# A change to a kernel

A Trainium2 kernel in Tile. Each change is traced through the code before it is run; then its result is given, and at the end why.

## The inputs

From the reference program:

~~~python
D_MODEL = 1024
BATCH = 1
SEQ = 2048
DEPTH = 1
DEC_BATCH = 8
DEC_SEQ = 4
PAST_LEN = 16384
PAGE_SIZE = 128
N_BRANCH = 4
BRANCH_W = D_MODEL // 2
CONV_W = 4
EPS = 1e-6
SSD_HEADDIM = 64
SSD_HEADS = BRANCH_W // SSD_HEADDIM
SSD_GROUPS = 2
SSD_RPG = SSD_HEADS // SSD_GROUPS
SSD_STATE = 64
SSD_CONV_CH = BRANCH_W + 2 * SSD_GROUPS * SSD_STATE
SSD_CHUNK = 128
S5_GROUP = 16
S5_GROUPS = BRANCH_W // S5_GROUP
S5_STATE = 64
ML_HEADS = 4
ML_HEADDIM = BRANCH_W // ML_HEADS
ML_CHUNK = 128
HG_HEADS = 4
HG_HEADDIM = BRANCH_W // HG_HEADS
HG_CHUNK = 64
IN_SPLITS = (BRANCH_W, SSD_CONV_CH, SSD_HEADS,
             BRANCH_W, BRANCH_W,
             BRANCH_W, BRANCH_W, BRANCH_W, ML_HEADS, ML_HEADS,
             BRANCH_W, BRANCH_W, BRANCH_W, BRANCH_W,
             N_BRANCH * D_MODEL)
D_IN = sum(IN_SPLITS)
kernel_name = "hybrid_ssd_s5_mlstm_hgrn2_decode_step"
F32 = jnp.float32
_first_inputs = setup_inputs
_narrow_inputs = setup_inputs
~~~

The reference program's inputs, by name, type and shape:

~~~text
x_prompt: float32 [1, 2048, 1024]
x_sample: float32 [8, 4, 1024]
state_ssd_conv: float32 [1, 8, 3, 768]
state_ssd: float32 [1, 8, 8, 64, 64]
state_s5_re: float32 [1, 8, 32, 64]
state_s5_im: float32 [1, 8, 32, 64]
state_mlstm_conv: float32 [1, 8, 3, 512]
state_mlstm_C: float32 [1, 8, 4, 128, 128]
state_mlstm_n: float32 [1, 8, 4, 128]
state_mlstm_m: float32 [1, 8, 4]
state_hgrn: float32 [1, 8, 4, 128, 128]
norm_w: float32 [1, 1024]
w_in: float32 [1, 1024, 10000]
ssd_conv_w: float32 [1, 4, 768]
ssd_conv_b: float32 [1, 768]
ssd_dt_bias: float32 [1, 8]
ssd_A_log: float32 [1, 8]
ssd_D: float32 [1, 8]
ssd_norm_w: float32 [1, 512]
s5_A_re: float32 [1, 32, 64]
s5_A_im: float32 [1, 32, 64]
s5_B_re: float32 [1, 32, 64, 16]
s5_B_im: float32 [1, 32, 64, 16]
s5_C_re: float32 [1, 32, 16, 64]
s5_C_im: float32 [1, 32, 16, 64]
s5_D: float32 [1, 512]
s5_log_dt: float32 [1, 32]
s5_glu_w: float32 [1, 512, 512]
ml_conv_w: float32 [1, 4, 512]
ml_conv_b: float32 [1, 512]
ml_wq: float32 [1, 4, 128, 128]
ml_wk: float32 [1, 4, 128, 128]
ml_wv: float32 [1, 4, 128, 128]
ml_i_bias: float32 [1, 4]
ml_f_bias: float32 [1, 4]
ml_norm_w: float32 [1, 512]
ml_skip: float32 [1, 512]
hg_lb_logits: float32 [1, 512]
hg_norm_w: float32 [1, 512]
w_branch: float32 [1, 4, 512, 1024]
w_out: float32 [1, 1024, 1024]
final_norm_w: float32 [1024]
~~~

## The kernel

This version passes the check below. Parts that the changes do not touch are left out, as marked.

~~~python
import math
from contextlib import ExitStack
import numpy as np
import concourse.bass as bass
import concourse.tile as tile
from concourse import mybir
F = mybir.dt.float32
FR = mybir.dt.float32r
BF = mybir.dt.bfloat16
I32 = mybir.dt.int32
AF = mybir.ActivationFunctionType
OP = mybir.AluOpType
AX = mybir.AxisListType
PSUM = bass.MemoryType.PSUM
P = 128
NTOK = 2048
NS = 32
NB = 4
TB = 512
TX = TB + NS
RW = 3 + TB + 56
EPS = 1e-6
KT = 8
WIDX = dict(xbc=0, u=6, gate=10, cx=14, cz=18, co=22, df=26, di=30, dq=34, dg=38, merge=42)
CV = dict(nw=0, scw=8, scb=32, mcw=38, mcb=54, snw=58, mnw=62, msk=66, hnw=70, hlb=74)
NCV = 78
RVD = dict(b=0, alog=16, D=24)
NRV = 32
CO = dict(ident=0, tri=136, lvl=264, tris=648, ustrs=680, mbt=712, msb=968, mrow=976)
NCO = 984
class K:
    def __init__(self, tc, ctx, ins, outs, nblocks=NB, parts="ABCD"):
        self.tc, self.nc, self.ctx = tc, tc.nc, ctx
        self.i, self.o = ins, outs
        self.nblocks = nblocks
        self.parts = parts
        self.wcount = 0
    def pool(self, name, bufs, **kw):
        return self.ctx.enter_context(self.tc.tile_pool(name=name, bufs=bufs, **kw))
    def setup(self):
# ... lines 41 to 53 left out
        self.cst = cp.tile([P, NCO], F, name="cst")
        self.cv = cp.tile([P, NCV], F, name="cv")
        self.rv = cp.tile([P, NRV], F, name="rv")
        self.dq = getattr(nc, DQ)
        c = self.cst
        self.ident = c[:, 0:128]
# ... lines 60 to 66 left out
        self.ones = cp.tile([P, P], F, name="ones")
        nc.vector.memset(self.ones, 1.0)
    def late_consts(self):
        nc = self.nc
        nc.sync.dma_start(self.cst[:, 136:], self.i["cst"][:, 136:])
        nc.sync.dma_start(self.cv, self.i["cvec"])
        nc.sync.dma_start(self.rv, self.i["rvec"].partition_broadcast(P))
    def cvec(self, name, j, n=1):
        o = CV[name] + j
        return self.cv[:, o:o + n]
    def rsqrt(self, v, tag, m=P):
        nc = self.nc
        y = self.sp.tile([P, 5], F, tag=tag + "_y", name=tag + "_y", bufs=2)[:m, :v.shape[1]]
        t = self.sp.tile([P, 5], F, tag=tag + "_t", name=tag + "_t", bufs=2)[:m, :v.shape[1]]
        v = v[:m]
        nc.vector.tensor_scalar(t.bitcast(I32), v.bitcast(I32), 1, None, op0=OP.logical_shift_right)
        nc.vector.tensor_scalar(y.bitcast(I32), t.bitcast(I32), -1, 0x5F3759DF, op0=OP.mult, op1=OP.add)
        for _ in range(3):
            nc.vector.tensor_tensor(t, y, y, op=OP.mult)
            nc.vector.scalar_tensor_tensor(t, t, -0.5, v, op0=OP.mult, op1=OP.mult)
            nc.vector.scalar_tensor_tensor(y, t, 1.5, y, op0=OP.add, op1=OP.mult)
        return y
    def role(self, tag, name):
        return self.mp.tile([P, 645], F, tag="r" + tag, name=name, bufs=ROLES[tag])
    def psum(self, shape, name, dense=False):
        pool = self.pp if dense else self.pm
        t = pool.tile([P, 512], F, tag="pj" if dense else "mx", name=name)
        return t
    def wtile(self, src, width=1024):
# ... lines 96 to 98 left out
        raw = self.wp.tile([P, WW], F, tag="wraw", name=f"wraw{n}", bufs=WRB)[:, :width]
        nc.sync.dma_start(raw, src)
        hi = self.wp.tile([P, WW], FR, tag="whi", name=f"whi{n}", bufs=WHB)[:, :width]
        nc.scalar.copy(hi, raw)
        lo = self.wp.tile([P, WW], FR, tag="wlo", name=f"wlo{n}", bufs=WHB)[:, :width]
# ... lines 104 to 108 left out
    def slices(self, nb):
        return [(0, 272), (272, 272)] if nb == 0 else [(0, 512)]
    def chunks(self, nb):
        r = [(c, c * 128, 128) for c in range(4)]
        return r + [(4, 512, NS)] if nb == 0 else r
    def proj_cm(self, nb, widx, evac, name):
        nc = self.nc
        hi, lo = self.wtile(self.i["win"][widx])
        hi = hi.rearrange("p (k m) -> p k m", k=KT)
        lo = lo.rearrange("p (k m) -> p k m", k=KT)
        for (o, n) in self.slices(nb):
            ps = self.psum(None, f"pj_{name}_{nb}_{o}", True)[:, :n]
            for k in range(KT):
                nc.tensor.matmul(ps, hi[:, k], self.xhi[k][:, o:o + n], start=(k == 0), stop=False)
                nc.tensor.matmul(ps, hi[:, k], self.xlo[k][:, o:o + n], start=False, stop=False)
                nc.tensor.matmul(ps, lo[:, k], self.xhi[k][:, o:o + n], start=False, stop=(k == KT - 1))
            evac(ps, o, n)
    def proj_tm(self, nb, src, evac, name, width=256):
        nc = self.nc
        w = []
        for half in range(2):
            hi, lo = self.wtile(src[half], 4 * width)
            w.append((hi.rearrange("p (k m) -> p k m", k=4), lo.rearrange("p (k m) -> p k m", k=4)))
        for (c, o, m), ps in self.token_major(nb, w, self.xhi, self.xlo, f"pt_{name}_{nb}", width):
            evac(ps, c, m)
# ... lines 134 to 147 left out
    def x_stats(self, nb):
        nc = self.nc
        ss = self.sp.tile([P, 5], F, tag="xss", name=f"xss{nb}", bufs=2)
        for c in range(4):
            xt = self.tm.tile([P, 1280], F, tag="tm", name=f"xt{nb}_{c}", bufs=TMB)[:, :1024]
            nc.sync.dma_start(xt, self.i["x"][nb * TB + c * P:nb * TB + (c + 1) * P, :])
            nc.scalar.activation(xt, xt, AF.Square, accum_out=ss[:, c:c + 1])
        v = self.sp.tile([P, 5], F, tag="xv", name=f"xv{nb}", bufs=2)
        nc.vector.tensor_scalar(v[:, :4], ss[:, :4], 1.0 / 1024, EPS, op0=OP.mult, op1=OP.add)
        self.xrs = self.rsqrt(v[:, :4], "xr")
    def first_x(self):
# ... lines 159 to 161 left out
        for (c, o, m) in self.chunks(0):
            if c < 4:
                xt = self.tm.tile([P, 1280], F, tag="tm", name=f"xt0_{c}", bufs=TMB)[:, :1024]
            else:
                xt = self.wp.tile([P, WW], FR, tag="wlo", name="xt0_s", bufs=WHB).bitcast(F)[:, :1024]
# ... lines 167 to 170 left out
        new = lambda n: [self.xp.tile([P, TX], FR, tag=f"{n}{k}", name=f"{n}0_{k}") for k in range(KT)]
        self.xhi, self.xlo = new("xhi"), new("xlo")
        for (c, o, m) in self.chunks(0):
            xt = xts[c][:m]
            ss = self.sp.tile([P, 5], F, tag="xss", name=f"xss0_{c}", bufs=2)
            junk = self.wp.tile([P, WW], FR, tag="whi", name=f"xsq0_{c}", bufs=WHB).bitcast(F)[:m, :1024]
            nc.scalar.activation(junk, xt, AF.Square, accum_out=ss[:m, 0:1])
            v = self.sp.tile([P, 5], F, tag="xv", name=f"xv0_{c}", bufs=2)
# ... lines 179 to 191 left out
    def load_x(self, nb):
        nc = self.nc
        rs = self.xrs
        rb = self.cm.tile([P, TX], F, tag="cm", name=f"rb{nb}", bufs=CMB)
# ... lines 196 to 201 left out
        for k in range(KT):
            xr = self.cm.tile([P, TX], F, tag="t2", name=f"xr{nb}_{k}", bufs=T2B)[:, :TB]
            nc.sync.dma_start(xr, self.i["xT"][:, k, (nb - 1) * TB:nb * TB])
            hi = self.xp.tile([P, TX], FR, tag=f"xhi{k}", name=f"xhi{nb}_{k}")
            lo = self.xp.tile([P, TX], FR, tag=f"xlo{k}", name=f"xlo{nb}_{k}")
# ... lines 207 to 212 left out
    def small_gates(self, nb):
        nc = self.nc
        ncc = 5 if nb == 0 else 4
        G = self.G
        gt = self.cm.tile([P, TX], F, tag="t2", name=f"gt{nb}", bufs=T2B)
# ... lines 218 to 230 left out
        self.dt = self.sp.tile([P, 5, 8], F, tag="dt", name=f"dt{nb}", bufs=2)
# ... lines 232 to 237 left out
    def merge(self, nb, i, m, o, n, w, th):
        nc = self.nc
        gh, gl = w
        pg = self.psum(None, f"pg_{nb}_{i}_{m}_{o}", True)[:, :n]
        for k in range(KT):
            nc.tensor.matmul(pg, gh[:, k], self.xhi[k][:, o:o + n], start=(k == 0), stop=False)
            nc.tensor.matmul(pg, gh[:, k], self.xlo[k][:, o:o + n], start=False, stop=False)
            nc.tensor.matmul(pg, gl[:, k], self.xhi[k][:, o:o + n], start=False, stop=(k == KT - 1))
        nc.scalar.activation(th, pg, AF.Tanh, scale=0.5)
    def merge_w(self, i, m):
        gh, gl = self.wtile(self.i["win"][WIDX["merge"] + i * 8 + m])
        return gh.rearrange("p (k m) -> p k m", k=KT), gl.rearrange("p (k m) -> p k m", k=KT)
    def merge_first(self, nb, i):
        self.acc = []
        for m in range(8):
            self.acc.append(self.xp.tile([P, TX], F, tag=f"acc{m}", name=f"acc{nb}_{m}"))
            w = self.merge_w(i, m)
            for (o, n) in self.slices(nb):
                self.merge(nb, i, m, o, n, w, self.acc[m][:, o:o + n])
            yield
    def gates(self, nb, i, first, last):
        nc = self.nc
        if last:
            self.mhi = [self.cm.tile([P, TX], F, tag="cm", name=f"mhi{nb}_{m}", bufs=CMB).bitcast(FR) for m in range(8)]
# ... lines 262 to 264 left out
        for m in range(8):
# ... lines 266 to 271 left out
            for (o, n) in self.slices(nb):
                a = self.acc[m][:, o:o + n]
                if not first:
                    th = self.cm.tile([P, TX], F, tag="t2", name=f"gth_{nb}_{i}_{m}_{o}", bufs=T2B)[:, :n]
# ... lines 276 to 293 left out
    def out(self, nb):
# ... lines 295 to 297 left out
        ss = self.sp.tile([P, 4, 5], F, tag="oss", name=f"oss{nb}", bufs=1)
# ... lines 299 to 303 left out
        for nq in range(4):
            r = self.tm.tile([P, 5, 256], F, tag="tm", name=f"res{nb}_{nq}", bufs=TMB)
            cs = slice(nq * 256, (nq + 1) * 256)
            if end and nq % 2 == 0:
                fnw = self.cm.tile([P, TX], F, tag="cm", name=f"fnw{nb}_{nq}", bufs=CMB)[:, :512]
# ... lines 309 to 317 left out
            for (c, o, m), ps in self.token_major(nb, w, self.mhi, self.mlo, f"po_{nb}_{nq}", 256, ks):
                nc.vector.tensor_tensor(r[:m, c], r[:m, c], ps, op=OP.add)
                junk = self.sp.tile([P, 256], BF, tag="osq", name=f"osq{nb}_{nq}_{c}", bufs=1)[:m]
# ... lines 321 to 330 left out
        v = self.sp.tile([P, 5], F, tag="ov", name=f"ov{nb}", bufs=1)
        v2 = self.sp.tile([P, 5], F, tag="ov2", name=f"ov2{nb}", bufs=1)
# ... lines 333 to 337 left out
        fnw = self.wp.tile([P, WW], F, tag="wraw", name=f"fnw{nb}", bufs=WRB)[:, :1024]
# ... lines 339 to 347 left out
    def out_end(self, nb, nq, c, m, ss, res, fw):
# ... lines 349 to 354 left out
        elif nq == 3 and c in (1, 3, 4):
            lo = c - 1 if c < 4 else 4
            v = self.sp.tile([P, 5], F, tag="ov", name=f"ov{nb}_{c}", bufs=1)[:, :c + 1 - lo]
# ... lines 358 to 373 left out
    def new_y(self, nb, i, j):
        hi = self.yp.tile([P, TX], FR, tag="yh", name=f"yh{nb}_{i}_{j}", bufs=YB)
        lo = self.yp.tile([P, TX], FR, tag="yl", name=f"yl{nb}_{i}_{j}", bufs=YB)
        self.y.setdefault(i, ([], []))
        self.y[i][0].append(hi)
        self.y[i][1].append(lo)
        return hi, lo
    def conv_tile(self, nb, widx, halo, hin, hout, w, b, name, dst=None):
        nc = self.nc
        raw = self.cm.tile([P, RW], F, tag="raw", name=f"raw_{name}_{nb}", bufs=2)
# ... lines 384 to 389 left out
        def evac(ps, o, n):
            n1 = min(n, TB - o)
            nc.scalar.copy(raw[:, 3 + o:3 + o + n1], ps[:, :n1])
            if n1 < n:
                nc.scalar.copy(rs[:, :, 3:7], ps[:, n1:n].rearrange("p (b t) -> p b t", b=8))
        self.proj_cm(nb, widx, evac, name)
        nc.gpsimd.tensor_copy(halo, raw[:, TB:TB + 3])
        acc = self.cm.tile([P, TX], F, tag="cm", name=f"cv_{name}_{nb}", bufs=CMB)
# ... lines 398 to 405 left out
        T = TX if nb == 0 else TB
        th = self.cm.tile([P, TX], F, tag="t2", name=f"th_{name}_{nb}", bufs=T2B)
# ... lines 408 to 413 left out
    def ssd_setup(self):
        nc, cp = self.nc, self.cp
        self.ssd_halo = cp.tile([P, 6, 3], F, name="ssd_halo")
        self.ssd_hin = cp.tile([P, 6, 8, 3], F, name="ssd_hin")
        nc.sync.dma_start(self.ssd_hin, self.i["ssd_conv"])
        self.ssd_hout = self.ssd_hin
        self.ssd_h = cp.tile([P, 256], F, name="ssd_h")
        nc.vector.memset(self.ssd_h, 0.0)
        self.negA = cp.tile([P, 8], F, name="negA")
        nc.scalar.activation(self.negA, self.rv[:, 16:24], AF.Exp)
        nc.vector.tensor_scalar(self.negA, self.negA, -1.0, None, op0=OP.mult)
        self.Dh = cp.tile([P, 8], F, name="Dh")
        nc.vector.tensor_scalar(self.Dh, self.rv[:, 24:32], 0.5, None, op0=OP.mult)
    def ssd_inproj(self, nb):
        nc = self.nc
        self.xbc = []
        T = TX if nb == 0 else TB
        for j in range(6):
            dst = None
            if j == 5:
                self.CTm = [self.cm.tile([P, TX], F, tag="cm", name=f"CT{nb}_{g}", bufs=CMB) for g in range(2)]
# ... lines 435 to 442 left out
    def ssd_z(self, nb):
        nc = self.nc
        self.zs = []
        self.G = G = self.sp.tile([P, 5, 16], F, tag="G", name=f"G{nb}", bufs=2)
        if nb == 0:
            nc.vector.memset(G, 0.0)
        for q in range(2):
            zt = self.tm.tile([P, 5, 256], F, tag="tm", name=f"zs{nb}_{q}", bufs=TMB)
            def evac(ps, c, m, zt=zt, b=slice(8 * q, 8 * q + 8)):
                nc.scalar.activation(zt[:m, c], ps[:, :256], AF.Tanh, scale=0.5)
                nc.vector.scalar_tensor_tensor(zt[:m, c], zt[:m, c], 1.0, ps[:, :256], op0=OP.add, op1=OP.mult)
                nc.vector.tensor_tensor(G[:m, c, b], ps[:, 256:264], self.rv[:m, b], op=OP.add)
# ... lines 455 to 459 left out
    def ssd_core(self, nb, c, m):
# ... lines 461 to 465 left out
        D = [self.cm.tile([P, TX], F, tag="cm", name=f"D{nm}_{g}", bufs=CMB)[:m, :4 * m] for g in range(2)]
# ... lines 467 to 474 left out
        BT, CT = self.xbc[4][:, o:o + m], [t[:, o:o + m] for t in self.CTm]
# ... lines 476 to 478 left out
        Bt = self.mp.tile([P, P], F, tag="ssdB", name=f"Bt{nm}", bufs=2)[:m]
# ... lines 480 to 495 left out
    def ssd_intra(self, nb, c, m, D, xdt):
        nc = self.nc
        yi = self.psum(None, f"yi{nb}_{c}")[:m]
        for h in range(8):
            hs = slice(h * 64, (h + 1) * 64)
            nc.tensor.matmul(yi[:, hs], D[h // 4][:, h % 4], xdt[:, hs], start=True, stop=True)
        return yi
# ... lines 503 to 516 left out
    def ssd_y(self, nb, c, m, yi, yo, xs):
# ... lines 518 to 528 left out
        v = self.sp.tile([P, 5], F, tag="yv", name=f"yv{nm}", bufs=2)
# ... lines 530 to 534 left out
    def ssd_mix(self, nb):
        nc = self.nc
        ncc = 5 if nb == 0 else 4
        self.a_all = self.sp.tile([P, 5, 8], F, tag="a_all", name=f"a_all{nb}", bufs=1)
        self.dtq = self.sp.tile([P, 5, 8], F, tag="dtq", name=f"dtq{nb}", bufs=1)
# ... lines 540 to 543 left out
        self.ea = self.sp.tile([P, 5, 8], F, tag="ea", name=f"ea{nb}", bufs=1)
        self.nac = self.sp.tile([P, 5, 8], F, tag="nac", name=f"nac{nb}", bufs=1)
        dec = self.sp.tile([P, 4, 4], F, tag="dec", name=f"dec{nb}", bufs=1)
        self.arow = [self.dp.tile([32, P], F, tag="arow", name=f"arow{nb}", bufs=2)]
        rows = self.cm.tile([P, TX], F, tag="t2", name=f"ssdr{nb}", bufs=T2B)
# ... lines 549 to 559 left out
        self.dte = self.sp.tile([P, 5, 8], F, tag="dte", name=f"dte{nb}", bufs=1)
# ... lines 561 to 563 left out
        if nb == 0:
            self.arow.append(self.dp.tile([8, NS], F, name="arows"))
            nc.tensor.matmul(pe[:NS, 64:72], self.tris, self.a_all[:NS, 4], start=True, stop=True)
            nc.scalar.activation(self.ea[:NS, 4], pe[:NS, 64:72], AF.Exp)
            nc.vector.tensor_scalar(self.nac[:NS, 4], pe[:NS, 64:72], -1.0, None, op0=OP.mult)
            nc.tensor.transpose(pe[:8, 256:256 + NS], self.nac[:NS, 4], self.ident[:NS, :NS])
            nc.scalar.mul(rows[:8, P:P + NS], pe[:8, 256:256 + NS], -1.0)
            self.dq.dma_start(self.arow[1], rows[:8, P:P + NS])
        self.yss = self.sp.tile([P, 2, 5], F, tag="yss", name=f"yss{nb}", bufs=1)
# ... lines 573 to 583 left out
        for j in range(4):
# ... lines 585 to 587 left out
            for c in range(4):
                nc.tensor.transpose(pt[:, c * P:(c + 1) * P], yt[:, c], self.ident)
            self.split(hi[:, :TB], lo[:, :TB], pt, self.cvec("snw", j))
            if nb == 0:
                pt = self.psum(None, f"ypts{nb}_{j}")
                nc.tensor.transpose(pt[:, :NS], yt[:NS, 4], self.ident[:NS, :NS])
                self.split(hi[:, TB:], lo[:, TB:], pt[:, :NS], self.cvec("snw", j))
    def finish(self, nb, i):
        T = TX if nb == 0 else TB
        ts, scale = self.yt[i]
        for j, t in enumerate(ts):
            hi, lo = self.new_y(nb, i, j)
            self.split(hi[:, :T], lo[:, :T], t[:, :T], scale)
    def split(self, hi, lo, src, scale):
        nc = self.nc
        nc.scalar.mul(hi, src, scale)
        nc.vector.scalar_tensor_tensor(lo, src, scale, hi.bitcast(F), op0=OP.mult, op1=OP.subtract)
    def ssd_sample(self, nb):
        nc = self.nc
        a = self.a_all[:NS, 4]
        hh = [self.yp.tile([P, TX], F, tag="yh" if u < 2 else "yl", name=f"ssd_h0{u}", bufs=YB)[:, :512]
# ... lines 609 to 612 left out
        tmp = self.cm.tile([P, TX], F, tag="t2", name="ssd_tmp", bufs=T2B)
# ... lines 614 to 622 left out
        for g in range(2):
            gs = slice(g * 64, (g + 1) * 64)
            nc.scalar.activation(dec[gs], pe[gs, 64:128].rearrange("p (b h) -> p b h", b=8)[:, :, 4 * g:4 * g + 4], AF.Exp)
        D, xdt, xs, xde, Bt, CT = self.ssd_core(nb, 4, NS)
# ... lines 627 to 631 left out
        for u in range(2):
            Bm.append(self.role("f", f"Bm{u}")[:NS, :512].rearrange("p (h t) -> p h t", h=4))
            nc.vector.tensor_tensor(Bm[u], Bt.unsqueeze(1).to_broadcast([NS, 4, P]),
                                    self.msb[:, 4 * u:4 * u + 4].unsqueeze(2).to_broadcast([NS, 4, P]), op=OP.mult)
        yo = self.psum(None, "yos")[:NS]
        for g in range(2):
            gs = slice(g * 64, (g + 1) * 64)
            cs = slice(g * 256, (g + 1) * 256)
            for b in range(8):
                nc.tensor.matmul(yo[:, cs], Cm[:, g, b], hh[b // 2][:, b % 2], start=(b == 0), stop=(b == 7))
# ... lines 642 to 645 left out
        for b2 in range(4):
            st = self.psum(None, f"sts{b2}").rearrange("p (b n) -> p b n", b=2)
            for b in range(2):
                for g in range(2):
                    gs = slice(g * 64, (g + 1) * 64)
                    nc.tensor.matmul(st[gs, b], Bm[b2 // 2][:, (b2 % 2) * 2 + b, gs], xde[:, g * 256:(g + 1) * 256],
                                     start=True, stop=True)
# ... lines 653 to 656 left out
    def ssd_final(self):
        nc = self.nc
        h = self.role("b", "ssdhf")[:, :256]
        nc.vector.tensor_scalar(h, self.ssd_h, 2.0, None, op0=OP.mult)
        nc.sync.dma_start(self.o["p_ssd"], h)
        nc.sync.dma_start(self.o["p_ssd_conv"], self.ssd_halo)
    def hg_setup(self):
        nc, cp = self.nc, self.cp
        self.S = [cp.tile([P, P], F, name=f"hgS{h}") for h in range(4)]
# ... lines 666 to 668 left out
        e = cp.tile([P, 4], F, name="hg_e")
        r = cp.tile([P, 4], F, name="hg_r")
# ... lines 671 to 675 left out
        self.hgc = cp.tile([P, 4, 4], F, name="hgc")
# ... lines 677 to 679 left out
        nc.vector.tensor_scalar(self.hgc[:, 3], self.hgc[:, 1], -1.0, 1.0, op0=OP.mult, op1=OP.add)
    def lvl(self, l):
        o = CO["lvl"] + (l + 1) * 64
        return self.cst[:, o:o + 64].bitcast(I32)
    def silu2(self, nb, widx, name):
        nc = self.nc
        t = self.cm.tile([P, TX], F, tag="cm", name=f"{name}_{nb}", bufs=CMB)
        def evac(ps, o, n):
            nc.scalar.activation(t[:, o:o + n], ps, AF.Tanh, scale=0.5)
            nc.vector.scalar_tensor_tensor(t[:, o:o + n], t[:, o:o + n], 1.0, ps, op0=OP.add, op1=OP.mult)
        self.proj_cm(nb, widx, evac, name)
        return t
    def tm_copy(self, nb, widx, name):
        t = self.tm.tile([P, 5, 256], F, tag="tm", name=f"{name}_{nb}", bufs=TMB)
        self.proj_tm(nb, self.i["win"][widx:widx + 2], lambda ps, c, m: self.nc.scalar.copy(t[:m, c], ps), name)
        return t
    def hg_head(self, nb, h):
        nc = self.nc
        if h % 2 == 0:
# ... lines 699 to 701 left out
        T = TX if nb == 0 else TB
        nm = f"{nb}_{h}"
        f = self.cm.tile([P, TX], F, tag="cm", name=f"hf{nm}", bufs=CMB)
        k0 = self.cm.tile([P, TX], F, tag="cm", name=f"hk0{nm}", bufs=CMB)
        def evac(ps, o, n):
            th = self.cm.tile([P, TX], F, tag="t2", name=f"hth{nm}_{o}", bufs=T2B)[:, :n]
            nc.scalar.activation(th, ps, AF.Tanh, scale=0.5)
            c = lambda i: self.hgc[:, i, h:h + 1]
            nc.vector.tensor_scalar(f[:, o:o + n], th, c(0), c(1), op0=OP.mult, op1=OP.add)
            nc.vector.tensor_scalar(k0[:, o:o + n], th, c(2), c(3), op0=OP.mult, op1=OP.add)
        self.proj_cm(nb, WIDX["df"] + h, evac, f"hf{h}")
        yield
        q = self.silu2(nb, WIDX["dq"] + h, f"hq{h}")
        qC = self.cm.tile([P, TX], F, tag="cm", name=f"hqc{nm}", bufs=CMB)
        nc.vector.tensor_tensor(qC[:, :T], q[:, :T], f[:, :T], op=OP.mult)
        X1 = self.role(HXR, f"hx{nm}")
        kR = self.cm.tile([P, TX], F, tag="cm", name=f"hk{nm}", bufs=CMB)
        x1, q4, qC4 = [t[:, :T].rearrange("p (b u) -> p b u", u=4) for t in (X1, q, qC)]
        nc.gpsimd.tensor_copy(x1[:, :, 0:2], q4[:, :, 1::2])
        nc.scalar.copy(q[:, 1:T:2], qC[:, 1:T:2])
        nc.vector.tensor_tensor(qC[:, 1:T:2], qC[:, 1:T:2], f[:, 0:T:2], op=OP.mult)
        nc.scalar.copy(x1[:, :, 2:4], qC4[:, :, 2:4])
        nc.gpsimd.tensor_tensor(kR[:, 0:T:2], k0[:, 0:T:2], f[:, 1:T:2], op=OP.mult)
        nc.scalar.copy(kR[:, 1:T:2], k0[:, 1:T:2])
        Cn = self.role("c", f"hC{nm}")
        nc.vector.tensor_tensor(Cn[:, :T // 2], f[:, 0:T:2], f[:, 1:T:2], op=OP.mult)
# ... lines 728 to 730 left out
        yield
        c4 = lambda t: t[:, :512].rearrange("p (c t) -> p c t", c=4)
        att = c4(self.role("a", f"hatt{nm}"))
        atts = None
        if nb == 0:
            atts = self.sp.tile([NS, NS], F, tag="atts", name=f"hatts{h}", bufs=2)
        pa = self.psum(None, f"hpa{nm}_d")
        for c in range(4):
            cs = slice(c * P, (c + 1) * P)
            nc.tensor.matmul(pa[:, cs], k0[:, cs], q[:, cs], start=True, stop=True)
        mk = self.cst[:, CO["lvl"]:CO["lvl"] + P]
        nc.vector.tensor_tensor(att, c4(pa), mk.unsqueeze(1).to_broadcast([P, 4, P]), op=OP.mult)
        if nb == 0:
            pa = self.psum(None, f"hpa{nm}_ds")
            nc.tensor.matmul(pa[:NS, :NS], k0[:, TB:TX], q[:, TB:TX], start=True, stop=True)
            nc.vector.tensor_tensor(atts, pa[:NS, :NS], mk[:NS, :NS], op=OP.mult)
        for l in range(1, 7):
            m = 1 << l
            pa = self.psum(None, f"hpa{nm}_{l}")
            if l == 1:
                for c in range(4):
                    cs = slice(c * P, (c + 1) * P)
                    nc.tensor.matmul(pa[:, cs], kR[:, cs], X1[:, cs], start=True, stop=True)
                todo = [(att, pa, P)]
                if nb == 0:
                    ps = self.psum(None, f"hpa{nm}_s")
                    nc.tensor.matmul(ps[:NS, :NS], kR[:, TB:TX], X1[:, TB:TX], start=True, stop=True)
                    todo.append((atts, ps[:NS, :NS], NS))
                for (at, ps, w) in todo:
                    av, pv = at, ps
                    if w == P:
                        av, pv = at.rearrange("p c t -> p (c t)"), ps
                    n4 = (4 if w == P else 1, w // 4)
                    sp4 = lambda t: t.rearrange("p (c b u) -> p c b u", c=n4[0], u=4)
                    av, pv = sp4(av), sp4(pv)
                    mkd = self.ident[:w, :w].bitcast(I32).rearrange("p (b u) -> p b u", u=4)[:, :, 1::2]
                    mku = self.lvl(1)[:w, :w // 2].rearrange("p (b u) -> p b u", u=2)
                    bc = lambda t: t.unsqueeze(1).to_broadcast([w, n4[0], n4[1], 2])
                    nc.vector.copy_predicated(av[:, :, :, 1::2], bc(mkd), pv[:, :, :, 0:2])
                    nc.vector.copy_predicated(av[:, :, :, 2:4], bc(mku), pv[:, :, :, 2:4])
            elif m <= 16:
                b = 64 // m
                up = lambda t, n: t.rearrange("p (b u m) -> p b u m", u=2, m=m)[:, :n, 1]
                pv = pa[:, 0:256].rearrange("p (c b m) -> p c b m", c=4, m=m)
                for c in range(4):
                    o = c * P
                    nc.tensor.matmul(pv[:, c], kR[:, o:o + P], up(qC[:, o:o + P], b), start=True, stop=True)
                mk = self.lvl(l)
                av = att.rearrange("p c (b u m) -> p c b u m", u=2, m=m)[:, :, :, 1]
                nc.vector.copy_predicated(av, mk.rearrange("p (b m) -> p b m", m=m).unsqueeze(1)
                                          .to_broadcast([P, 4, b, m]), pv)
            else:
                pa = pa.rearrange("p (c t) -> p c t", c=4)
                for c in range(4):
                    o = c * P
                    for u in ((0, 64) if m == 32 else (0,)):
                        nc.tensor.matmul(pa[u:u + m, c, u + m:u + 2 * m], kR[:, o + u:o + u + m],
                                         qC[:, o + u + m:o + u + 2 * m], start=True, stop=True)
                for u in ((0, 64) if m == 32 else (0,)):
                    nc.scalar.copy(att[u:u + m, :, u + m:u + 2 * m], pa[u:u + m, :, u + m:u + 2 * m])
            if m > 2:
                n = TB // m if m > 4 else n
            nn = T if m <= 2 else TB
            b = nn // (2 * m)
            qv = qC[:, :nn].rearrange("p (b u m) -> p b u m", u=2, m=m)
            kv = kR[:, :nn].rearrange("p (b u m) -> p b u m", u=2, m=m)
            Cv = C[:, co:co + 2 * b].rearrange("p (b u) -> p b u", u=2)
            nc.vector.tensor_tensor(qv[:, :, 1], qv[:, :, 1], Cv[:, :, 0:1].to_broadcast([P, b, m]), op=OP.mult)
# ... lines 799 to 806 left out
        for c in range(4):
            nc.tensor.transpose(pk[:, c], kR[:, c * P:(c + 1) * P], self.ident)
        krt = c4(self.role("b", f"hkrt{nm}"))
        nc.scalar.copy(krt, pk)
        pd = self.psum(None, f"hpd{nm}").rearrange("p (c t) -> p c t", c=4)
        po = self.psum(None, f"hpo{nm}").rearrange("p (c t) -> p c t", c=4)
        S = self.S[h]
        for c in range(4):
            nc.tensor.matmul(pd[:, c], krt[:, c], v[:, c], start=True, stop=True)
        for c in range(4):
            nc.tensor.matmul(po[:, c], att[:, c], v[:, c], start=True, stop=False)
            nc.tensor.matmul(po[:, c], qC[:, c * P:(c + 1) * P], S, start=False, stop=True)
            nc.vector.scalar_tensor_tensor(S, S, C[:, co + c:co + c + 1], pd[:, c], op0=OP.mult, op1=OP.add)
        ncc = 5 if nb == 0 else 4
        on = self.role("e", f"hon{nm}").rearrange("p (c t) -> p c t", c=5)[:, :, 0:P]
        ss = self.sp.tile([P, 5], F, tag="hss", name=f"hss{nm}", bufs=2)
        if nb == 0:
            nc.vector.memset(ss, 1.0)
            pos = self.hg_sample(nb, h, v, atts, kR, qC, Cn[:, co4:co4 + T // 4][:, P:])
            nc.scalar.activation(on[:NS, 4], pos, AF.Square, accum_out=ss[:NS, 4:5])
        for c in range(4):
            nc.scalar.activation(on[:, c], po[:, c], AF.Square, accum_out=ss[:, c:c + 1])
        yield
        vv = self.sp.tile([P, 5], F, tag="hvv", name=f"hvv{nm}", bufs=2)
# ... lines 831 to 834 left out
        for c in range(4):
            nc.tensor.transpose(pt[:, c * P:(c + 1) * P], on[:, c], self.ident)
        nw = self.cvec("hnw", h)
        nc.vector.scalar_tensor_tensor(gs[:, :TB], pt, nw, gs[:, :TB], op0=OP.mult, op1=OP.mult)
        if nb == 0:
            nc.scalar.mul(on[:NS, 4], pos, rs[:NS, 4:5])
            pt = self.psum(None, f"hpts{nm}")
            nc.tensor.transpose(pt[:, :NS], on[:NS, 4], self.ident[:NS, :NS])
            nc.vector.scalar_tensor_tensor(gs[:, TB:TX], pt[:, :NS], nw, gs[:, TB:TX], op0=OP.mult, op1=OP.mult)
        self.yt.setdefault(3, ([], 0.5))[0].append(gs)
    def hg_sample(self, nb, h, v, atts, kR, qC, C4):
        nc = self.nc
        S0 = self.tm.tile([P, 1280], F, tag="tm", name=f"hS0{h}", bufs=TMB)[:, :1024].rearrange("p (b v) -> p b v", b=8)
        nc.sync.dma_start(S0, self.i["hgrn"][:, h])
        qk = self.role("d", f"hqm{h}")
        qm = qk[:, :256].rearrange("p (b t) -> p b t", b=8)
        nc.vector.tensor_tensor(qm, qC[:, TB:TX].unsqueeze(1).to_broadcast([P, 8, NS]), self.mbt, op=OP.mult)
        pos = self.psum(None, f"hpos{h}")[:NS, :P]
        nc.tensor.matmul(pos, atts, v[:NS, 4], start=True, stop=False)
        for b in range(8):
            nc.tensor.matmul(pos, qm[:, b], S0[:, b], start=False, stop=(b == 7))
        pk = self.psum(None, f"hpks{h}")[:NS, :P]
        nc.tensor.transpose(pk, kR[:, TB:TX], self.ident)
        kt = qk[:NS, 256:256 + P]
        nc.scalar.copy(kt, pk)
        nc.vector.tensor_tensor(S0, S0, C4.unsqueeze(2).to_broadcast([P, 8, P]), op=OP.mult)
        for u in range(2):
            pd = self.psum(None, f"hpds{h}_{u}").rearrange("p (b v) -> p b v", b=4)
            us = slice(4 * u, 4 * u + 4)
            vm = self.role("f", f"hvm{h}_{u}")[:NS, :512].rearrange("p (b t) -> p b t", b=4)
            nc.vector.tensor_tensor(vm, v[:NS, 4].unsqueeze(1).to_broadcast([NS, 4, P]),
                                    self.msb[:, us].unsqueeze(2).to_broadcast([NS, 4, P]), op=OP.mult)
            nc.tensor.matmul(pd, kt, vm, start=True, stop=True)
            nc.vector.tensor_tensor(S0[:, us], S0[:, us], pd, op=OP.add)
        nc.sync.dma_start(self.o["s_hgrn"][:, h], S0)
        return pos
    def hg_final(self):
        for h in range(4):
            self.nc.sync.dma_start(self.o["p_hgrn"][:, h], self.S[h])
    def ml_setup(self):
        nc, cp = self.nc, self.cp
        self.ml_halo = cp.tile([P, 4, 3], F, name="ml_halo")
        self.ml_hin = cp.tile([P, 4, 8, 3], F, name="ml_hin")
        nc.sync.dma_start(self.ml_hin, self.i["ml_conv"])
        self.ml_hout = self.ml_hin
        self.C = [cp.tile([P, 129], F, name=f"mlC{h}") for h in range(4)]
        for h in range(4):
            nc.gpsimd.memset(self.C[h], 0.0)
        self.mcar = cp.tile([4, 1], F, name="mcar")
        nc.vector.memset(self.mcar, 0.0)
        self.m0 = cp.tile([4, 8], F, name="m0")
        nc.sync.dma_start(self.m0, self.i["ml_m"])
        self.n0 = cp.tile([P, 4, 8], F, name="n0")
        nc.sync.dma_start(self.n0, self.i["ml_n"])
        ng = cp.tile([P, P + NS], F, name="neg")
        nc.sync.dma_start(ng, self.i["neg"])
        self.neg, self.negs = ng[:, :P], ng[:NS, P:]
        self.mlM = [self.dp.tile([P, P], F, name=f"mlM{h}") for h in range(4)]
        for h in range(4):
            wt = self.cm.tile([P, TX], F, tag="t2", name=f"mlwt{h}", bufs=T2B)[:, :2 * P]
# ... lines 895 to 897 left out
            m = self.cm.tile([P, TX], F, tag="t2", name=f"mlMs{h}", bufs=T2B)[:, :P]
            nc.scalar.copy(m, pm)
            nc.sync.dma_start(self.mlM[h], m)
        self.skh = cp.tile([P, 4], F, name="skh")
        nc.vector.tensor_scalar(self.skh, self.cv[:, CV["msk"]:CV["msk"] + 4], 0.5, None, op0=OP.mult)
    def ml_rows(self, nb):
        nc = self.nc
        T = TX if nb == 0 else TB
        row = lambda n: self.cm.tile([P, TX], F, tag="cm", name=f"{n}{nb}", bufs=CMB)
# ... lines 907 to 948 left out
        self.mlrd = self.dp.tile([4, TX], F, tag="mlrd", name=f"mlrd{nb}", bufs=2)
        self.dq.dma_start(self.mlrd[:, :T], r[:, :T])
        ncc = 5 if nb == 0 else 4
        self.mlc = self.sp.tile([P, 5, 3, 4], F, tag="mlc", name=f"mlc{nb}", bufs=2)
# ... lines 953 to 963 left out
        self.mcs = self.sp.tile([P, 48], F, tag="mcs", name=f"mcs{nb}", bufs=2)
# ... lines 965 to 969 left out
    def ml_head(self, nb, h):
        nc = self.nc
        T = TX if nb == 0 else TB
        if h % 2 == 0:
            self.so = self.tm.tile([P, 5, 256], F, tag="tm", name=f"so{h}_{nb}", bufs=TMB)
            def evac(ps, c, m, so=self.so):
                nc.scalar.activation(so[:m, c], ps, AF.Tanh, scale=0.5)
# ... lines 977 to 981 left out
        KS = 0.5 * P ** -0.5
        w = self.mp.tile([P, 3, P], F, tag="mlw", name=f"mlw{nm}", bufs=2)
# ... lines 984 to 991 left out
        q = self.cm.tile([P, TX], F, tag="cm", name=f"mq{nm}", bufs=CMB)
# ... lines 993 to 996 left out
        c4 = lambda t: t[:, :512].rearrange("p (c t) -> p c t", c=4)
        nc.gpsimd.memset(va[:, :, 128:129], 1.0)
        pv = self.psum(None, f"mpv{nm}").rearrange("p (c t) -> p c t", c=4)
# ... lines 1000 to 1008 left out
        W = c4(Wr)
        self.dq.dma_start(Wr[:, :512], self.mlrd[h, :TB].partition_broadcast(P))
        nc.gpsimd.tensor_tensor(W, W, self.neg.unsqueeze(1).to_broadcast([P, 4, P]), op=OP.add)
# ... lines 1012 to 1022 left out
        C = self.C[h]
# ... lines 1024 to 1042 left out
        d = self.sp.tile([P, 5], F, tag="mld", name=f"mld{nm}", bufs=2)
        st = self.sp.tile([P, 5, 6], F, tag="mlst", name=f"mlst{nm}", bufs=2)
        ag = self.sp.tile([P, 5, 2], F, tag="mlag", name=f"mlag{nm}", bufs=2)
# ... lines 1046 to 1059 left out
        vv = self.sp.tile([P, 5], F, tag="mlvv", name=f"mlvv{nm}", bufs=2)
# ... lines 1061 to 1076 left out
    def ml_sample(self, h, w, xc, xs, nd, KS):
        nc = self.nc
        ss = slice(TB, TX)
        C0 = self.tm.tile([P, 1280], F, tag="tm", name=f"mC0{h}", bufs=TMB)[:, :1032].rearrange("p (b v) -> p b v", b=8)
        nc.sync.dma_start(C0[:, :, 0:128], self.i["ml_C"][:, h])
        nc.gpsimd.tensor_copy(C0[:, :, 128], self.n0[:, h])
        qk = self.sp.tile([P, 2, NS], F, tag="mqks", name=f"mqks{h}", bufs=1)
# ... lines 1084 to 1090 left out
        pv = self.psum(None, f"mpvs{h}")[:NS]
        xm = self.sp.tile([P, NS], F, tag="mxs", name=f"mxs{h}", bufs=1)
# ... lines 1093 to 1096 left out
        W = self.sp.tile([NS, NS], F, tag="mWs", name=f"mWs{h}", bufs=1)
# ... lines 1098 to 1100 left out
        we = self.sp.tile([NS, 1], F, tag="mwe", name=f"mwe{h}", bufs=1)
# ... lines 1102 to 1109 left out
        nc.vector.tensor_tensor(qm, q.unsqueeze(1).to_broadcast([P, 8, NS]), self.mbt, op=OP.mult)
# ... lines 1111 to 1117 left out
        cs = self.mcs[:, 16 + h * 8:24 + h * 8]
        nc.vector.tensor_tensor(C0, C0, cs.unsqueeze(2).to_broadcast([P, 8, 129]), op=OP.mult)
# ... lines 1120 to 1132 left out
    def ml_final(self):
        nc = self.nc
        for h in range(4):
            wk = self.mp.tile([P, 3, P], F, tag="mlw", name=f"mlwf{h}", bufs=2)[:, 0]
            nc.sync.dma_start(wk, self.i["mlw"][h, :, 1])
            pc = self.psum(None, f"mlCf{h}")[:, :129]
            nc.tensor.matmul(pc, wk, self.C[h], start=True, stop=True)
            nc.scalar.mul(self.C[h], pc, 0.5 * P ** -0.5)
            nc.sync.dma_start(self.o["p_ml_Cn"][:, h], self.C[h])
        nc.sync.dma_start(self.o["p_ml_m"], self.mcar)
        nc.sync.dma_start(self.o["p_ml_conv"], self.ml_halo)
# ... lines 1144 to 1196 left out
        tt(cs, b, cq, op=OP.mult)
        tt(u, a, sq, op=OP.mult)
        tt(cs, cs, u, op=OP.subtract)
# ... lines 1200 to 1213 left out
    def s5_setup(self):
# ... lines 1215 to 1217 left out
        self.dT = [dp.tile([P, 1024], F, name=f"dT{q}") for q in range(4)]
        self.dLB = [dp.tile([P, 1024], F, name=f"dLB{q}") for q in range(4)]
        self.dLC = [dp.tile([P, 1024], F, name=f"dLC{q}") for q in range(4)]
        self.dTab = [dp.tile([P, 1024], F, name=f"dTab{q}") for q in range(4)]
        scr, Bc, Cc, Db = [self.xp.tile([P, TX], F, tag=f"acc{4 + u}", name=f"s5c{u}") for u in range(4)]
        tile = lambda n: self.cm.tile([P, TX], F, tag="cm", name=n, bufs=CMB)
        self.s5t = tile("s5t1"), tile("s5t2")
        self.nscr = 0
        def take():
            self.nscr += 1
            return scr[:, self.nscr * 16 - 16:self.nscr * 16]
# ... lines 1229 to 1238 left out
        sn, cs = t16("sn"), t16("cs")
        self.sincos(th, sn, cs)
        ar, ai = t16("ar"), t16("ai")
        tt(ar, mag, cs, op=OP.mult)
# ... lines 1243 to 1260 left out
        up = [pw[:, 128 * v:128 * v + 128].rearrange("p (g j) -> p g j", j=8) for v in range(2)]
# ... lines 1262 to 1270 left out
        self.a4 = cp.tile([P, 2, 32], F, name="s5a4")
# ... lines 1272 to 1275 left out
        av = self.a4.rearrange("p v (g w) -> p v g w", w=2)
# ... lines 1277 to 1280 left out
        self.Hc = cp.tile([P, 32], F, name="s5Hc")
# ... lines 1282 to 1293 left out
        self.r8 = cp.tile([P, 32], F, name="s5r8")
# ... lines 1295 to 1334 left out
        for q in range(4):
# ... lines 1336 to 1341 left out
            XB = [gcj(big("s5Xr")), gcj(big("s5Xi"))]
# ... lines 1343 to 1345 left out
            for h in range(2):
                LB = big(f"s5LB{h}_")
# ... lines 1348 to 1364 left out
            T = self.tm.tile([P, 1280], F, tag="tm", name=f"s5Tm{q}", bufs=TMB)[:, :1024]
# ... lines 1366 to 1376 left out
            LC = [gcj(big("s5Lr")), gcj(big("s5Li"))]
# ... lines 1378 to 1384 left out
    def s5_inproj(self, nb):
        nc = self.nc
        dram = lambda n, q, k: self.dp.tile([8, P, k], F, tag=f"s5{n}{q}", name=f"s5{n}{nb}_{q}", bufs=2)
# ... lines 1388 to 1393 left out
        for q in range(4):
            ut = self.cm.tile([P, TX], F, tag="cm", name=f"s5u{nb}_{q}", bufs=CMB)
            if nb == 0:
                us = self.cm.tile([P, TX], F, tag="t2", name=f"s5us{q}", bufs=T2B)[:, :128]
                nc.gpsimd.memset(us, 0.0)
            def evac(ps, o, n):
                n1 = min(n, TB - o)
                uv = ut[:, :TB].rearrange("p (j k) -> p j k", j=8)[:, :, o // 8:(o + n1) // 8]
                nc.scalar.copy(uv, ps[:, :n1].rearrange("p (k j) -> p j k", j=8))
                if n1 < n:
                    for v in range(2):
                        nc.scalar.copy(us[:, 96 * v:96 * v + 32].rearrange("p (j b) -> p j b", j=4),
                                       ps[:, n1:n].rearrange("p (b j) -> p j b", j=4))
# ... lines 1407 to 1412 left out
    def s5_quarter(self, nb, q):
# ... lines 1414 to 1420 left out
        U = self.role("a", f"s5U{nm}")[:, :640].rearrange("p (g k) -> p g k", g=8)
# ... lines 1422 to 1425 left out
        big = lambda nme: self.tm.tile([P, 1280], F, tag="tm", name=f"{nme}{nm}", bufs=TMB)[:, :1024]
        LB = big("s5b")
        self.dq.dma_start(LB, self.dLB[q])
        LB = LB.rearrange("p (g m) -> p g m", g=8)
# ... lines 1430 to 1432 left out
        E = []
# ... lines 1434 to 1455 left out
        inj = self.sp.tile([P, 8], F, tag="s5inj", name=f"s5inj{nm}", bufs=2)
# ... lines 1457 to 1461 left out
        H = self.role("f", f"s5H{nm}")[:, :584].rearrange("p (g k) -> p g k", g=8)
# ... lines 1463 to 1470 left out
        if samp:
            hn = self.sp.tile([P, 8, 8], F, tag="s5hn", name=f"s5hn{q}", bufs=1)
            hs = self.sp.tile([P, 8, 8], F, tag="s5hs", name=f"s5hs{q}", bufs=1)
# ... lines 1474 to 1484 left out
        for i in range(2):
# ... lines 1486 to 1495 left out
            th = self.cm.tile([P, TX], F, tag="t2", name=f"s5th{nm}_{i}", bufs=T2B)[:, :4 * n] \
# ... lines 1497 to 1505 left out
    def s5_out(self, nb):
        nc = self.nc
        T = TX if nb == 0 else TB
        m1, gh, gl = [], [], []
        self.yt[1] = (m1, 0.125)
        pv = lambda t: t[:, :TB].rearrange("p (j k) -> p k j", j=8)
# ... lines 1512 to 1514 left out
        for q in range(4):
            g = self.cm.tile([P, TX], F, tag="t2", name=f"s5gr{nb}_{q}", bufs=T2B)
# ... lines 1517 to 1519 left out
            hi = self.cm.tile([P, TX], F, tag="cm", name=f"s5gh{nb}_{q}", bufs=CMB).bitcast(FR)
            if q % 2 == 0:
                los = self.tm.tile([P, 1280], F, tag="tm", name=f"s5gl{nb}_{q}", bufs=TMB).bitcast(FR)
# ... lines 1523 to 1533 left out
        for m in range(4):
# ... lines 1535 to 1538 left out
            th = self.cm.tile([P, TX], F, tag="t2", name=f"s5sg{nb}_{m}", bufs=T2B)
# ... lines 1540 to 1551 left out
    def s5_final(self):
        self.nc.sync.dma_start(self.o["p_s5"], self.Hc)
    def setups(self):
        self.ssd_setup()
        self.ml_setup()
        self.hg_setup()
# ... lines 1558 to 1584 left out
    def finals(self):
        self.ssd_final()
        self.hg_final()
        self.ml_final()
        self.s5_final()
def steps(order):
    for s in order.split():
        name, n = (s.split("*") + ["1"])[:2]
        for _ in range(int(n)):
            yield name
ORDER0 = ('z*2 i x*3 z w u x*3 u*2 w S u S*4 M S M S w S*5 M w*6 q2*2 q0 M q0*2 q1 M*4 q1 g0*8 q1 q2 q3 o q3*2 o*6 r*2 m0*2 o m1*2 f1 m0*2 m1 m0*2 g1*2 m1*2 m2 m3 m2*2 g1 m2*2 g1*2 m2 h0 h1 h0 m3*2 g1 m3 g1 h0 g1 h1 h0*3 m3 h1 f2 h1 g2 h1 g2*3 h0 g2 h1 g2 h2*6 h3*4 g2 h2 h3 g2 h3 f3 g3*8 O*2 s l*4 O l O l*3 O')
ORDER = ('u x u z q0*2 x u q0 z q1*2 M z u x*3 q2*2 x q1 M*2 q3*3 M S M*2 q2 S*2 M S*7 o r M m0 r o m0 m1 m0*2 o m0 g0 m1 g0*2 m1 m0 g0 h0 m1 g0*3 o m1 m2 m3 m2 o m2 g0 m2 o*3 f1 m2 m3 g1 m2 h1 g1*3 m3*2 g1*4 h0 s m3 f2 h0*2 g2 h1 h0*2 h1*2 g2 h0 h1 g2 h1 h2*4 h3*2 h2 g2*2 h2 h3*2 h2 g2*2 h3 g2 h3 f3 g3*8 O l*4 O l*4 O*3')
WW = 1056
DQ = "sync"
TMB = 4
CMB = 13
T2B = 3
ROLES = dict(a=2, b=1, c=1, d=1, e=1, f=2)
YB = 4
WRB = 3
WHB = 3
LOD = 640
PPB = 3
HXR = "f"
# ... lines 1609 to 1628 left out
def neg_consts():
    c = np.zeros((P, P + NS), np.float32)
    r, q = np.arange(P), np.arange(NS)
    c[:, :P] = np.where(r[:, None] > r[None, :], -1e30, 0.0)
    ok = (q[:, None] // 4 == q[None, :] // 4) & (q[:, None] <= q[None, :])
    c[:NS, P:] = np.where(ok, 0.0, -1e30)
    return c
def cols_cm(w):
    n = w.shape[1] // P
    return w.reshape(-1, P, n, P).transpose(2, 1, 0, 3).reshape(n, P, -1)
def cols_tm(w, m=256):
    n = w.shape[1] // m
    return w.reshape(2, 4, P, n, m).transpose(3, 0, 2, 1, 4).reshape(n * 2, P, 4 * m)
def chan(v):
    v = v.reshape(v.shape[:-1] + (-1, P))
    return np.moveaxis(np.moveaxis(v, -1, 0), -1, 1)
# ... lines 1645 to 1688 left out
OUTS = dict(y=(NTOK + NS, 1024), p_ssd_conv=(P, 6, 3), s_ssd_conv=(P, 6, 8, 3), p_ssd=(P, 256), s_ssd=(P, 8, 256),
# ... lines 1690 to 1714 left out
_ORDER = ("y_prompt y_sample p_ssd_conv s_ssd_conv p_ssd s_ssd p_s5_re s_s5_re p_s5_im s_s5_im p_ml_conv s_ml_conv "
          "p_ml_C s_ml_C p_ml_n s_ml_n p_ml_m s_ml_m p_hgrn s_hgrn").split()
def kernel(**inputs):
# ... lines 1718 to 1721 left out
    for name, a in layout(inputs).items():
        arrays[f"in_{name}_dram"] = a
        ins[name] = nc.dram_tensor(f"in_{name}_dram", a.shape, mybir.dt.from_np(a.dtype), kind="ExternalInput").ap()
    for name, shape in OUTS.items():
        outs[name] = nc.dram_tensor(f"out_{name}_dram", shape, F, kind="ExternalOutput").ap()
# ... lines 1727 to 1733 left out
~~~

## The check

Each version is built for the chip and then run in the instruction-level simulator with its race detector on. The run must end, and the outputs must be finite and agree with the reference within bounds. A version can fail by a data race, a semaphore race, a deadlock, NaN or inf, wrong values, a read of memory that it has not written, or a refusal by the build. The simulator fills memory that was never written with NaN and refuses most reads of bytes that still belong to an earlier tile. Tile gives a tile its slot at its first write; tiles of one tag take their slots in the order in which the code first writes them, while other ready work may be reordered; a deadlock over slots is found when the kernel is built. The race detector takes semaphore waits and drains, with what follows from them, as order. Queue order serves between TensorE's matmuls and transposes, except in the row-tile case below; on another engine it does not order a compute instruction's write after an earlier compute instruction's read, whatever the distance. It also counts as data races, when nothing orders them, two engines on one PSUM bank and 32-partition quadrant, reads included; two matmuls from different row tiles of one tiling mode into one bank and quadrant; and two Pool instructions in which different Q7 cores both read or both write the same 16 partitions, the cores being counted from each operand's start partition. A wait on an engine's compute instruction covers its earlier compute instructions. Most reads of SBUF or PSUM bytes last written under another tensor's name are refused, padding included.

## Change 1, to the kernel above

~~~diff
--- before.py
+++ after.py
@@ -695,6 +695,7 @@
         return t
     def hg_head(self, nb, h):
         nc = self.nc
+        LH = (0, 64)
         if h % 2 == 0:
             self.hv = self.tm_copy(nb, WIDX["di"] + h, f"hv{h}")
             yield
@@ -735,11 +736,13 @@
         if nb == 0:
             atts = self.sp.tile([NS, NS], F, tag="atts", name=f"hatts{h}", bufs=2)
         pa = self.psum(None, f"hpa{nm}_d")
+        mk = self.cst[:, CO["lvl"]:CO["lvl"] + P]
         for c in range(4):
-            cs = slice(c * P, (c + 1) * P)
-            nc.tensor.matmul(pa[:, cs], k0[:, cs], q[:, cs], start=True, stop=True)
-        mk = self.cst[:, CO["lvl"]:CO["lvl"] + P]
-        nc.vector.tensor_tensor(att, c4(pa), mk.unsqueeze(1).to_broadcast([P, 4, P]), op=OP.mult)
+            for u in LH:
+                cs = slice(c * P + u, c * P + u + 64)
+                nc.tensor.matmul(pa[u:u + 64, cs], k0[:, cs], q[:, cs], start=True, stop=True)
+        nc.vector.memset(att, 0.0)
+        nc.vector.copy_predicated(att, mk.bitcast(I32).unsqueeze(1).to_broadcast([P, 4, P]), c4(pa))
         if nb == 0:
             pa = self.psum(None, f"hpa{nm}_ds")
             nc.tensor.matmul(pa[:NS, :NS], k0[:, TB:TX], q[:, TB:TX], start=True, stop=True)
@@ -749,8 +752,9 @@
             pa = self.psum(None, f"hpa{nm}_{l}")
             if l == 1:
                 for c in range(4):
-                    cs = slice(c * P, (c + 1) * P)
-                    nc.tensor.matmul(pa[:, cs], kR[:, cs], X1[:, cs], start=True, stop=True)
+                    for u in LH:
+                        cs = slice(c * P + u, c * P + u + 64)
+                        nc.tensor.matmul(pa[u:u + 64, cs], kR[:, cs], X1[:, cs], start=True, stop=True)
                 todo = [(att, pa, P)]
                 if nb == 0:
                     ps = self.psum(None, f"hpa{nm}_s")
@@ -773,8 +777,10 @@
                 up = lambda t, n: t.rearrange("p (b u m) -> p b u m", u=2, m=m)[:, :n, 1]
                 pv = pa[:, 0:256].rearrange("p (c b m) -> p c b m", c=4, m=m)
                 for c in range(4):
-                    o = c * P
-                    nc.tensor.matmul(pv[:, c], kR[:, o:o + P], up(qC[:, o:o + P], b), start=True, stop=True)
+                    for u in LH:
+                        o = c * P + u
+                        nc.tensor.matmul(pv[u:u + 64, c, u // (2 * m):u // (2 * m) + b // 2], kR[:, o:o + 64],
+                                         up(qC[:, o:o + 64], b // 2), start=True, stop=True)
                 mk = self.lvl(l)
                 av = att.rearrange("p c (b u m) -> p c b u m", u=2, m=m)[:, :, :, 1]
                 nc.vector.copy_predicated(av, mk.rearrange("p (b m) -> p b m", m=m).unsqueeze(1)
~~~

### Trace

1. The hunks, in order.
- Hunk 1: adds the constant `LH = (0, 64)`. No buffer is touched.
- Hunk 2: the matmul into `hpa{nm}_d` (pool `pm`, tag `mx`, [128, 512] fp32, one bank) is split into two per chunk, with outputs `pa[u:u+64, cs]` and 64-wide `cs`. The mask multiply into `att` (role `a`) becomes a `memset` and a `copy_predicated` that names all of `c4(pa)`. `mk` moves up.
- Hunk 3: level l = 1. The matmul into `hpa{nm}_1` is split the same way. Its readers are unchanged.
- Hunk 4: levels m = 4, 8, 16. The matmul into `pv` is split into two with half the partitions and half the blocks. Its reader is unchanged.

2. Hunk 2, writes, run by hand.
- c=0, u=0: `cs` = 0:64; partitions 0-63, columns 0-63.
- c=0, u=64: `cs` = 64:128; partitions 64-127, columns 64-127.
- c=2, u=0: partitions 0-63, columns 256-319.
- c=3, u=64: partitions 64-127, columns 448-511.

`k0[:, cs]` is [128, 64], so K=128, M=64, N=64. Per chunk, two diagonal 64×64 blocks are written. Partitions 0-63 at columns 128c+64 to 128c+127, and partitions 64-127 at columns 128c to 128c+63, are written by no instruction of this tile. That is half the bank.

3. Do the two matmuls collide in PSUM? Both read operands from partition 0 over 128 rows, so they share a row tile. They differ in column tile (0 and 64) and write quadrants 0-1 and 2-3. The check accepts queue order between TensorE instructions of one row tile. The Trainium skill, "TensorE: Matmul & The Clock Gate", states that the column tile is the output's start partition and may be 0, 32, 64 or 96, so 64 is legal.

4. Do the `start=True` flags destroy data? The Trainium skill, "PSUM — Partial Sum Buffer", states that a first matmul clears only the written-bits of the bank on its quadrants, and that unwritten bytes keep their old data. Every matmul here is `start=True, stop=True`, so nothing accumulates and the diagonal blocks stay intact. The same statement means the off-diagonal blocks are not zeroed; they hold what the slot held before.

5. Hunk 2, the read. `nc.vector.copy_predicated(att, mk.bitcast(I32)..., c4(pa))`, with `c4` taking `t[:, :512]`: the source access pattern covers 128 partitions × 512 columns, the unwritten blocks of step 2 included. Question: do those bytes belong to `hpa{nm}_d`? No line writes them under that name; the `memset` targets `att`, not `pa`. The mask chooses which elements land in `att`, but it does not narrow the source pattern. The mask is itself tensor data, applied element by element along the stream.

6. What do those bytes hold? Tag `mx` serves every non-dense `self.psum` call. In `ORDER0`, `h0` comes after the `S`, `q` and `m` steps, which use such tiles (`yi`, `mpv`, `ypts`), and `mpv` is a [128, 4, 128] view of a full bank. The slot handed to `hpa0_0_d` has therefore very likely carried earlier tiles. The pool's `bufs` is in `setup`, which is left out, but PSUM has 8 banks and `mx` tiles before `h0` far outnumber them. The bytes were last written under another tensor's name, or never written. The check refuses most reads of bytes last written under another name, padding included.

7. Legality of the new VectorE instructions. `memset(att, 0.0)` writes a [128, 4, 128] fp32 SBUF view. `copy_predicated` has one PSUM input and an SBUF mask starting at partition 0, as `att` does, so there is one PSUM tensor input only. The memset and the copy write the same tile on one engine, and Tile tracks that write-after-write by tile history. The memset is now the first write of `att`; it precedes the copy in code, and no other role `a` tile is written between them, so the order of first writes in that tag is unchanged.

8. Values of hunk 2, were the read allowed. A multiply by `mk` equals a predicated copy onto zeros only if `mk` holds 0 and 1 and is zero off the two diagonal blocks. `consts` is left out, so the mask contents cannot be checked. One printed fact helps: for m = 64 the branch copies `att[0:64, :, 64:128]` from its own matmul, so the upper off-diagonal block is filled at that later level. The `atts` path still uses `mk[:NS, :NS]`, defined earlier now, with the same value.

9. Hunk 3. The writes to `hpa{nm}_1` are those of step 2. The readers are `copy_predicated(av[:, :, :, 1::2], bc(mkd), pv[:, :, :, 0:2])` and the one on `pv[:, :, :, 2:4]`. With `n4` = (4, 32) and u = 4, the first names columns 4b and 4b+1 for b = 0 to 31 on all 128 partitions. On partition 0, b = 16 gives column 64, which no matmul of this tile writes. Together the two read the whole bank. `mkd` is taken from the identity, so its selected elements lie in the diagonal blocks, but the source patterns cover foreign bytes again.

10. Hunk 4, indices. For m = 4: b = 16, `pv` is [128, 4, 16, 4]. u=0 writes blocks 0:8 on partitions 0-63; u=64 gives 64 // 8 = 8, blocks 8:16 on partitions 64-127. `up(qC[:, o:o+64], 8)` has 64/8 = 8 blocks of 4, which is 32 columns and matches. For m = 8: b = 8, blocks 0:4 and 4:8, 32 columns. For m = 16: b = 4, blocks 0:2 and 2:4, 32 columns. Block 8 at m = 4 corresponds to tokens 64 to 71, so the positions agree with the old layout. All indices are in bounds.

11. Hunk 4, the read. `copy_predicated(av, ..., pv)` names all of `pv`, columns 0-255 on 128 partitions. Blocks 8:16 on partitions 0-63 and blocks 0:8 on partitions 64-127 are unwritten at m = 4, and likewise at 8 and 16. Before the change `pv[:, c]` filled them all. This is the third instance of the same read. By contrast the m ≥ 32 branch writes sub-blocks and reads `pa[u:u + m, :, u + m:u + 2 * m]`, exactly what it wrote.

12. Space and waits. No tile is added and no pool grows. The removed multiply carried the wait on the matmuls and the slot wait for `att`; the copy and the memset take these over through Tile's tracking.

13. Weighing. The build should accept the operands, no race or slot cycle was found, and the arithmetic may well be right on the selected elements. The fault present on every schedule is the source pattern that covers PSUM bytes not written under the tile's name. It is met first at the `copy_predicated` from `hpa0_0_d` in block 0, head 0, and again at levels 1 to 4. The version would pass only if the simulator checked just the elements the mask selects and the unseen masks stay in the diagonal blocks. The forecast is a refused read of another tile's data.

Verdict before the run: it reads memory that it has not written, or goes out of bounds (chance of passing: 17 in 100).

### Result

The version read memory that it had not written, or went out of bounds.

~~~text
RuntimeError: Attempt to read data for psum tensor hpa0_0_d_7040 (id: 317) accessed memory that's potentially conflicting with
  - mpq0_3_6426 (line 93, 
~~~

## Trying a fix

Steps 5 and 6 found it: hpa0_0_d_7040 (id 317) is the tile read by the hunk 2 copy, and mpq0_3_6426, allocated at line 93, is an earlier holder of its bytes. The message is cut there. Steps 9 and 11 name the same slip at levels 1 to 4.

~~~diff
--- before.py
+++ after.py
@@ -743,5 +743,8 @@
                 nc.tensor.matmul(pa[u:u + 64, cs], k0[:, cs], q[:, cs], start=True, stop=True)
         nc.vector.memset(att, 0.0)
-        nc.vector.copy_predicated(att, mk.bitcast(I32).unsqueeze(1).to_broadcast([P, 4, P]), c4(pa))
+        for u in LH:
+            hr = slice(u, u + 64)
+            nc.vector.copy_predicated(att[hr, :, hr], mk[hr, hr].bitcast(I32).unsqueeze(1).to_broadcast([64, 4, 64]),
+                                      c4(pa)[hr, :, hr])
         if nb == 0:
             pa = self.psum(None, f"hpa{nm}_ds")
@@ -770,7 +773,10 @@
                     mkd = self.ident[:w, :w].bitcast(I32).rearrange("p (b u) -> p b u", u=4)[:, :, 1::2]
                     mku = self.lvl(1)[:w, :w // 2].rearrange("p (b u) -> p b u", u=2)
-                    bc = lambda t: t.unsqueeze(1).to_broadcast([w, n4[0], n4[1], 2])
-                    nc.vector.copy_predicated(av[:, :, :, 1::2], bc(mkd), pv[:, :, :, 0:2])
-                    nc.vector.copy_predicated(av[:, :, :, 2:4], bc(mku), pv[:, :, :, 2:4])
+                    hw = min(w, 64)
+                    for u in range(0, w, hw):
+                        hr, hb = slice(u, u + hw), slice(u // 4, (u + hw) // 4)
+                        bc = lambda t: t[hr, hb].unsqueeze(1).to_broadcast([hw, n4[0], hw // 4, 2])
+                        nc.vector.copy_predicated(av[hr, :, hb, 1::2], bc(mkd), pv[hr, :, hb, 0:2])
+                        nc.vector.copy_predicated(av[hr, :, hb, 2:4], bc(mku), pv[hr, :, hb, 2:4])
             elif m <= 16:
                 b = 64 // m
@@ -784,6 +790,9 @@
                 mk = self.lvl(l)
                 av = att.rearrange("p c (b u m) -> p c b u m", u=2, m=m)[:, :, :, 1]
-                nc.vector.copy_predicated(av, mk.rearrange("p (b m) -> p b m", m=m).unsqueeze(1)
-                                          .to_broadcast([P, 4, b, m]), pv)
+                mv = mk.rearrange("p (b m) -> p b m", m=m)
+                for u in LH:
+                    hr, hb = slice(u, u + 64), slice(u // (2 * m), u // (2 * m) + b // 2)
+                    nc.vector.copy_predicated(av[hr, :, hb], mv[hr, hb].unsqueeze(1)
+                                              .to_broadcast([64, 4, b // 2, m]), pv[hr, :, hb])
             else:
                 pa = pa.rearrange("p (c t) -> p c t", c=4)
~~~

Each predicated copy now names only the half-partition, half-block regions that its own matmuls wrote, at level 0, level 1 and m = 4, 8, 16. The 32-row sample path keeps its full range. The memset supplies the skipped zeros, and m = 64 fills the upper block. No tile is added. What remains is the mask contents, likely 0 and 1 within the diagonal blocks, and the build's acceptance of patterns with three free dimensions that no longer merge. Chance of passing: 88 in 100.

The patched version passed the check.

The run confirms the cure, and that `memset` and the narrowed copies still give outputs within bounds; it was not run on a chip. It does not prove the level 1 and m = 4, 8, 16 hunks singly, since one run tested all three. The split matmuls stay. Given up are the full-width copies: each predicated read of the prompt tile becomes two. The m ≥ 32 branch needs no mending.

## Why change 1 failed

The rule that decides the case comes from the check: most reads of bytes last written under another tensor's name are refused, and here the mask did not exempt the read. Before the change, the `pa[:, cs]` matmuls filled the whole bank ahead of the read.

The Trainium skill, "PSUM — Partial Sum Buffer", states that unwritten bytes keep old data and stay readable. A chip would therefore likely be harmed only if a mask selected off-diagonal elements; the masks are in left-out `consts`. If no mask selects them, the narrowed copies leave the same values in `att` as the refused ones would, and the patch then removes the refused reads without changing a result on a chip.

The trace in hindsight. Steps 2, 5 and 6 decided it. Step 6 is false in one detail: in `ORDER0` four of the `m3` steps follow the first `h0`, one of them after `h0*3`, so not all `m` steps precede `h0`; its conclusion stands, since tiles of that tag came before. Step 6 guessed the earlier occupant with the pool size left out, and step 8 rested on the unseen `consts`. The failing result shows that the two conditions of step 13 did not both hold. The patched version copies nothing off the diagonal blocks below m = 64 and still passes, so most likely the masks were harmless and the simulator checks the whole source pattern; with `consts` unseen this is inferred. The reads of steps 9 and 11 were not reached in the failing run; the patched version narrows both.

To carry over. When a matmul is narrowed to sub-blocks of a PSUM tile, compare each reader's full source access pattern with the bytes now written. Do not count on a predicate mask to exempt unselected source elements from the check on bytes written under another tile's name.
